# A change to a kernel

A Trainium2 kernel in raw Bass. Each change is traced through the code before it is run; then its result is given, and at the end why.

## The inputs

From the reference program:

~~~python
D_MODEL = 1024
BATCH = 1
SEQ = 256
DEPTH = 1
A_HEADS = 4
A_HEAD_DIM = 128
A_WIDTH = A_HEADS * A_HEAD_DIM
A_CHUNK = 128
B_WIDTH = 512
B_KERNEL = 31
C_HEADS = 8
C_NOPE = 64
C_ROPE = 32
C_QK_DIM = C_NOPE + C_ROPE
C_VDIM = 64
C_Q_RANK = 384
C_KV_RANK = 256
Q_BLOCK = 128
ROPE_THETA = 10000.0
N_BRANCHES = 3
N_EXPERTS = 16
EXPERT_FF = 1536
CAPACITY_FACTOR = 2
EPS = 1e-6
IN_SIZES = (
    A_WIDTH,
    A_WIDTH,
    A_WIDTH,
    A_WIDTH,
    4 * A_HEADS,
    2 * B_WIDTH,
    C_Q_RANK,
    C_KV_RANK,
    C_ROPE,
    N_BRANCHES * D_MODEL,
)
IN_WIDTH = int(sum(IN_SIZES))
IN_OFFSETS = tuple(int(o) for o in np.cumsum(IN_SIZES)[:-1])
GDN_HEADS = 4
GDN_DK = 128
GDN_DV = 128
HG_HEADS = 4
HG_DK = 128
HG_DV = 128
GDN_QK = GDN_HEADS * GDN_DK
GDN_V = GDN_HEADS * GDN_DV
HG_K = HG_HEADS * HG_DK
HG_V = HG_HEADS * HG_DV
D_MIX = GDN_V + HG_V
D_IN = 2 * GDN_QK + 2 * GDN_V + 2 * GDN_HEADS + 2 * HG_K + 2 * HG_V
CONV_K = 4
CHUNK = 64
N_EXPERTS_2 = 64
TOP_K = 8
def setup_inputs(seed=0):
    out = dict(first_inputs(seed))
    for name, value in second_inputs(seed + 1).items():
        if name != "x":
            out[name + "_2"] = value
    return out
def setup_inputs(seed=0):
    import zlib
    import numpy as np
    out = dict(_drawn_inputs(seed))
    spreads = {}
    factors = {'conv_ln_b': 8.355,
     'cq_norm_g': 6.627,
     'ckv_norm_g': 3.955,
     'q_norm_g': 7.836,
     'k_norm_g': 4.671,
     'norm1_w_2': 3.488,
     'gdn_norm_w_2': 23.901,
     'hg_lb_2': 4.297,
     'hg_norm_w_2': 21.193,
     'final_norm_w_2': 8.706,
     'a_norm_g': 7.57,
     'conv_b': 5.151,
     'conv_ln_g': 8.0,
     'ffn_norm_g': 5.501,
     'norm2_w_2': 7.29,
     'router_bias_2': 5.324}
    for name, (base, spread) in spreads.items():
        noise = np.random.default_rng([zlib.crc32(name.encode()), seed]).standard_normal(out[name].shape)
        drawn = base * np.exp(spread * noise) if base else spread * noise
        out[name] = __import__('jax').numpy.asarray(drawn.astype(out[name].dtype))
    for name, factor in factors.items():
        out[name] = (out[name] * factor).astype(out[name].dtype)
    return out
~~~

## The kernel

This version passes the check below. Parts that the changes do not touch are left out, as marked.

~~~python
from contextlib import ExitStack
import numpy as np
import concourse.bass as bass
from concourse import mybir
from concourse.alu_op_type import AluOpType as ALU
F32 = mybir.dt.float32
F32R = mybir.dt.float32r
ACT = mybir.ActivationFunctionType
AX = mybir.AxisListType
P = 128
S = 256
TT = S // P
D = 1024
KD = D // P
# ... lines 15 to 23 left out
def slot_of(n):
    if n < N_MIX1:
        return n % MIX1_SLOTS
    if n in ASIDE:
        return SLOTS + ASIDE.index(n)
# ... lines 29 to 40 left out
AH, AD = 4, 128
# ... lines 42 to 44 left out
E1, FF, CAP = 16, 1536, 32
GH, HH = 4, 4
CONV2 = 4
E2, DE, NG2, TOPG, TOPK = 64, 256, 8, 4, 8
ROUTE_SCALE = 2.5
LEVELS = 7
# ... lines 51 to 63 stand in the diff
    out = wide[:2]
    for i in range(14):
        out += [mixed[i], wide[i + 2]]
    return out + mixed[14:]
GROUPS = slot_groups()
N_GROUPS = len(GROUPS)
# ... lines 70 to 74 left out
VEC = dict(mix_g=8, conv_w=124, conv_b=4, ln_g=4, ln_b=4, a_g=4, cq_g=3, ckv_g=2, qn_g=96, kn_g=96,
           b_i=1, b_f=1, ffn_g=8, router=128, c=8, b_ada=48, n1w=8, conv2_w=48, a_log=1, dt=1, og=8,
           lb0=4, lb1=4, n2w=8, router2=512, rbias=64)
CST = dict(ident=128, ones=128, eps=1, row=1, tri=128, mmask=768, levels=LEVELS * 128, iota=32, gbefore=64,
# ... lines 79 to 88 left out
def build(nc, x_in, stream_in, experts_in, vec_in, cst_in, finw_in, out, order, e1_groups=E1 // 4):
    ctx = ExitStack()
    with ctx:
# ... lines 92 to 94 left out
        def sem(name):
            if name not in sems:
                sems[name] = ctx.enter_context(nc.semaphore(name))
            return sems[name]
# ... lines 99 to 105 left out
        xnT = sb("xnT", KD * S).ap().rearrange("p (k s) -> p k s", k=KD)
# ... lines 107 to 112 left out
        bank = [ctx.enter_context(nc.psum_tensor(f"bank{i}", [P, 512], F32)).ap() for i in range(8)]
# ... lines 114 to 116 left out
        def C(name, a=0, b=None):
            lo, hi = COFF[name]
            return cst[:, lo + a:(hi if b is None else lo + b)]
        ident, ones, tri = C("ident"), C("ones"), C("tri")
        def cols(base, at, *dims):
            n = int(np.prod(dims))
            v = base[:, at:at + n]
            if len(dims) == 2:
                v = v.rearrange("p (a b) -> p a b", a=dims[0])
            if len(dims) == 3:
                v = v.rearrange("p (a b c) -> p a b c", a=dims[0], b=dims[1])
            if len(dims) == 4:
                v = v.rearrange("p (a b c d) -> p a b c d", a=dims[0], b=dims[1], c=dims[2])
            return v
        def spread(v, n):
            return v.unsqueeze(2).to_broadcast([v.shape[0], v.shape[1], n])
        def repeated(v, n):
            return v.unsqueeze(1).to_broadcast([v.shape[0], n, v.shape[1]])
# ... lines 135 to 137 left out
        numbers = ctx.enter_context(nc.sbuf_tensor("numbers", [P, 2 * P], mybir.dt.uint32)).ap()
# ... lines 139 to 158 left out
            def mark(self, ins):
                ins.then_inc(self.s, 1)
                self.n += 1
                return self.n
            def settle(self, n=None):
                self.eng.wait_ge(self.s, self.n if n is None else n)
            def link(self, ins):
                self.mark(ins)
                self.settle()
        landed = [sem(f"landed{i}") for i in range(SLOTS)] + [sem("landed_extra")] * EXTRA
        piece_used = sem("piece_used")
# ... lines 170 to 227 left out
        ones_row = C("ones", 0, 1).to_broadcast([P, S])
# ... lines 229 to 307 left out
        hid2 = [work[:, w0 + DE * i:w0 + DE * (i + 1)] for i in range(2)]
        w0 += 2 * DE
        hid2T = [cols(work, w0 + DE * i, 2, P) for i in range(2)]
# ... lines 311 to 313 left out
        posT, gateT = work[0:E2, w0:w0 + S], work[0:E2, w0 + S:w0 + 2 * S]
# ... lines 315 to 319 left out
        mask2 = cols(work, w0, TT, E2)
# ... lines 321 to 323 left out
        keys, taken = work[:, w0:w0 + E2], work[:, w0 + E2:w0 + 2 * E2]
        w0 += 2 * E2
        NS = N_EXPERT_SLOTS
        slot_key, slot_owner, slot_left, slot_is = (work[:, w0 + NS * i:w0 + NS * (i + 1)] for i in range(4))
        w0 += 4 * NS
        place, slot_gate = cols(work, w0, TT, NS), cols(work, w0 + TT * NS, TT, NS)
# ... lines 330 to 333 left out
        owner, fetched = numbers[:, 0:NS], numbers[:, NS:2 * NS]
        H_BANK, Y_BANK, T_BANK, G_BANK = bank[0:4]
        y_acc = [[bank[4 + 2 * t + half] for half in range(2)] for t in range(TT)]
# ... lines 337 to 340 left out
        score, sel, msel, chosen = (cols(work, r0 + 128 * i, TT, E2) for i in range(4))
# ... lines 342 to 349 left out
        def _(pe):
# ... lines 351 to 355 left out
            def release(ins, name=None):
                ins.then_inc(piece_used, 1)
# ... lines 358 to 705 left out
            def gate_up(n, it, e, i):
# ... lines 707 to 717 left out
                for p in range(12):
# ... lines 719 to 725 left out
                    last.then_inc(piece_used, 1)
# ... lines 727 to 734 left out
            def down(n, it, e, j):
                pe.wait_ge(sem("hiddenT_ready"), e + 1)
                for q in range(6):
# ... lines 738 to 745 left out
                    last.then_inc(piece_used, 1)
# ... lines 747 to 792 left out
            def weighted_keys(n):
                if n:
                    pe.wait_ge(sem("level_ready"), n)
                kk, qq = (hk, hq) if n == 0 else (hK, hQ)
# ... lines 797 to 962 left out
            for g in range(4):
                ps = fill(f"gate_rows{g}")
                for i in range(4):
                    j = 32 + 4 * g + i
                    last = pe.matmul(ps[:, i * P:(i + 1) * P], modc[:, j:j + 1].to_broadcast([P, P]), ident,
# ... lines 968 to 984 left out
            for k in range(KD):
                j = k % 2
                last = pe.matmul(ps[E2 * j:E2 * (j + 1), 0:S], V("router2", k * E2, (k + 1) * E2), xnT[:, k, :],
# ... lines 988 to 991 left out
            for t in range(TT):
                last = pe.matmul(ps[:, t * E2:(t + 1) * E2], logit2_parts[:, t * P:(t + 1) * P], by_expert2,
                                 start=True, stop=True)
            complete(last, "router2")
            drain_banks()
            first2 = len(order)
            def next_piece(n):
# ... lines 999 to 1049 stand in the diff
                if g < N_GROUPS:
                    n = len(GROUPS[g][1])
                    ups[g] = [[at + part * n + i for i in range(n)] for part in range(2)]
                    at += 2 * n
                if g:
                    n = len(GROUPS[g - 1][1])
                    downs[g - 1] = [at + i for i in range(n)]
                    at += n
            def gather(b, q, out_):
                pe.wait_ge(sem("onehot2_ready"), b + 1)
                for kk in range(2):
                    k = 2 * q + kk
                    for t in range(TT):
                        for part in (x_high, x_low):
                            last = pe.matmul(out_[:, kk * S:(kk + 1) * S], part[:, t, k * P:(k + 1) * P],
                                             onehot2[b % 2][:, t, :], start=(t == 0 and part is x_high),
                                             stop=(t == TT - 1 and part is x_low))
                last.then_inc(sem("gathered"), 1)
            def turn_weighted(g):
                pe.wait_ge(sem("weighted2_ready"), g + 1)
                for t in range(TT):
                    last = pe.transpose(T_BANK[:, S + t * P:S + (t + 1) * P], weighted2[g % 2][:, t, :], ident)
                return last
            def gate_up2(g):
                width, slots = GROUPS[g]
                pe.wait_ge(sem("xg2_by_act"), 2 * (g // 2 + 1))
                pe.wait_ge(sem("xg2_by_dve"), 2 * (g // 2 + 1))
                for part in range(2):
                    w = [cols(next_piece(n), 0, 4, 2 * DE) for n in ups[g][part]]
                    for kk in range(4):
                        k = 4 * part + kk
                        for i in range(len(slots)):
                            c = P * (g % 2) + width * i
                            last = pe.matmul(H_BANK[width * i:width * (i + 1), :], xg2[g // 2 % 2][:, k, c:c + width],
                                             w[i][:, kk, :], start=(k == 0), stop=(k == KD - 1))
                            if kk == 3:
                                last.then_inc(piece_used, 1)
            def down2(g, half):
                width, slots = GROUPS[g]
                w = [cols(next_piece(n), 0, 2, D) for n in downs[g]]
                for f in range(2):
                    for i in range(len(slots)):
                        last = pe.matmul(Y_BANK[width * i:width * (i + 1), :],
                                         hid2T[g % 2][:, f, width * i:width * (i + 1)],
                                         w[i][:, f, half * 512:(half + 1) * 512], start=(f == 0), stop=(f == 1))
                        if f and half:
                            last.then_inc(piece_used, 1)
                if half == 0:
                    last.then_inc(sem("y_full"), 1)
            def scatter(g):
                pe.wait_ge(sem("oneT_ready"), g + 1)
                for half in range(2):
                    pe.wait_ge(sem("y_low_ready"), 2 * g + half + 1)
                    for t in range(TT):
                        for y in (y_high, y_low):
                            last = pe.matmul(y_acc[t][half], oneT[g % 3][:, t, :], y[:, half * 512:(half + 1) * 512],
# ... lines 1106 to 1148 stand in the diff
            def inverse_root(out_, in_, n):
                steps.link(act.activation(out_, in_, ACT.Ln, scale=1.0 / n,
                                          bias=C("eps")[0:in_.shape[0]]))
                return act.activation(out_, out_, ACT.Exp, scale=-0.5)
            def square_sums(n, updates=0):
                for t in range(TT):
# ... lines 1155 to 1159 left out
                inverse_root(rstd, sq_sum, D).then_inc(sem("rstd_ready"), 1)
# ... lines 1161 to 1177 left out
            inverse_root(rstd, sq_sum, D).then_inc(sem("rstd_ready"), 1)
# ... lines 1179 to 1181 left out
            for k in range(4, KD):
                ins = act.activation(xnT[:, k, 0:P], held("xT01")[:, (k - 4) * P:(k - 3) * P], ACT.Copy,
                                     scale=V("mix_g", k, k + 1))
            ins.then_inc(emptied("xT01"), 1)
            def mix_high(i):
                if i < len(by_parts):
                    n = order.index(by_parts[i])
                    act.wait_ge(landed[slot_of(n)], 16 * landings(n))
                    if i >= 3:
                        act.wait_ge(piece_used, order.index(by_parts[i - 3]) + 1)
# ... lines 1192 to 1195 left out
            act.activation(x1_high, xnT, ACT.Copy).then_inc(sem("factor_high"), 1)
# ... lines 1197 to 1377 left out
            for q in range(2, 4):
                act.wait_ge(piece_used, order.index(f"wo{q - 2}") + 1)
# ... lines 1380 to 1387 left out
            inverse_root(rstd, sq_sum, D).then_inc(sem("rstd_ready"), 1)
# ... lines 1389 to 1409 left out
            def gate_of(it, j):
                done = first1 + 12 if j == 0 else it * 72 + (first1 + 6 + 18 * j)
                act.wait_ge(piece_used, done)
# ... lines 1413 to 1416 left out
            def outputs_of(it, last_group):
                act.wait_ge(piece_used, it * 72 + (first1 + (72 if last_group else 84)))
# ... lines 1419 to 1443 left out
            def read(name, out_, width=512, func=ACT.Copy, **kw):
                act.wait_ge(*full(name))
                n = out_.shape[0]
                act.activation(out_, held(name)[0:n, 0:width], func, **kw).then_inc(emptied(name), 1)
# ... lines 1448 to 1471 left out
            def split2_high(i):
                n = order.index(by_parts2[i])
                act.wait_ge(landed[slot_of(n)], 16 * landings(n))
                if i >= 2:
                    act.wait_ge(piece_used, order.index(by_parts2[i - 2]) + 1)
                act.activation(part2_high[i % 2], ring[slot_of(n)].ap(), ACT.Copy).then_inc(sem("w_high"), 1)
            act.wait_ge(sem("xnT_ready"), 4)
            act.activation(x2_high, xnT, ACT.Copy).then_inc(sem("factor_high"), 1)
# ... lines 1480 to 1576 left out
            for n in range(1, LEVELS):
# ... lines 1578 to 1596 left out
                else:
                    for i in {4: [0], 5: [1], 6: [2, 3]}[n]:
                        act.wait_ge(piece_used, N_PIECES + i - SLOTS + 1)
# ... lines 1600 to 1614 left out
            first2 = order.index("sha")
# ... lines 1616 to 1625 left out
            modulated_rest("xW")
            tokens2_high(1)
            act.preload_act_table_set("sigmoid_and_others")
            act.wait_ge(*full("router2"))
            act.activation(wide(score), held("router2")[:, 0:TT * E2],
                           ACT.Sigmoid).then_inc(emptied("router2"), 1)
# ... lines 1632 to 1648 stand in the diff
                    k = 2 * q + i
                    ins = act.activation(xg2[b % 2][:, k, :], in_[:, i * S:(i + 1) * S], ACT.Identity,
                                         scale=scol1[:, k:k + 1], bias=modc[:, 16 + k:17 + k])
                ins.then_inc(sem("xg2_by_act"), 1)
            def gates_of(g):
                act.activation(gate_junk, T_BANK[:, S:2 * S], ACT.Copy,
                               accum_out=place_gate[:, g:g + 1]).then_inc(sem("place_gate_ready"), 1)
            def y_of(g, half):
                act.wait_ge(sem("y_full") if half == 0 else piece_used,
                            g + 1 if half == 0 else first2 + 3 + used_after_down(g))
                if g:
# ... lines 1660 to 1667 stand in the diff
                b, q = g // 2 + 1, 2 * (g % 2)
                if g < N_GROUPS:
                    act.wait_ge(piece_used, first2 + 3 + used_after_up(g))
# ... lines 1671 to 1685 stand in the diff
            for t in range(TT):
                act.wait_ge(sem("x_updated"), 2 * TT + t + 1)
                steps.link(act.activation(xn_t[:, t, :], x_t[:, t, :], ACT.Square,
                                          accum_out=sq_sum[:, t:t + 1]))
                inverse_root(rstd[:, t:t + 1], sq_sum[:, t:t + 1], D).then_inc(sem("rstd_ready"), 1)
        @block.vector
        def _(dve):
            steps = Steps(dve, sem("vector_steps"))
            tt, ts, stt = dve.tensor_tensor, dve.tensor_scalar, dve.scalar_tensor_tensor
# ... lines 1695 to 1701 left out
            def scale_x(n):
                dve.wait_ge(sem("rstd_ready"), n)
                for t in range(TT):
                    ts(xn_t[:, t, :], x_t[:, t, :], rstd[:, t:t + 1], None, ALU.mult).then_inc(sem("x_normed"), 1)
            scale_x(1)
            for t, half in ((0, 0), (1, 0), (1, 1)):
                dve.wait_ge(*full(f"xT{t}{half}"))
                tt(xnT[:, 4 * half:4 * half + 4, t * P:(t + 1) * P], cols(held(f"xT{t}{half}"), 0, 4, P),
# ... lines 1710 to 1712 left out
            by_32 = ident.rearrange("p (a b) -> p a b", b=32)[:, :, 0]
            dve.tensor_reduce(quarters, by_32, AX.X, ALU.add).then_inc(sem("c_ready"), 1)
            dve.wait_ge(sem("factor_high"), 1)
            tt(x1_low, xnT, x1_high, ALU.subtract).then_inc(sem("factor_low"), 1)
            def mix_rest(i):
                n = order.index(by_parts[i])
                dve.wait_ge(sem("w_high"), i + 1)
                tt(ring_r[slot_of(n)].ap(), ring[slot_of(n)].ap(), part_high[i % 3],
                   ALU.subtract).then_inc(sem("w_rest"), 1)
# ... lines 1722 to 1727 left out
            stt(rows[4], rows[1], -1.0, rows[1], ALU.mult, ALU.max).then_inc(sem("forget_abs"), 1)
# ... lines 1729 to 1911 left out
            def factor_low(name, low, whole, high):
                dve.wait_ge(sem("factor_high"), split_factor(name))
                tt(low, whole, high, ALU.subtract).then_inc(sem("factor_low"), 1)
# ... lines 1915 to 1917 left out
            def weights_rest(name, high):
                n = order.index(name)
                dve.wait_ge(sem("w_high"), split_weights(name))
                tt(ring_r[slot_of(n)].ap(), ring[slot_of(n)].ap(), high, ALU.subtract).then_inc(sem("w_rest"), 1)
# ... lines 1922 to 1963 left out
            def tokens_low(t):
                dve.wait_ge(sem("xn_high_ready"), t + 1)
                stt(xn_low[:, t, :], x_t[:, t, :], rstd[:, t:t + 1], xn_high[:, t, :], ALU.mult,
                    ALU.subtract).then_inc(sem("xn_low_ready"), 1)
# ... lines 1968 to 2010 left out
            def hiddenT_of(it, j):
                dve.wait_ge(sem("hidden_turned"), it * 4 + (j + 1))
                dve.wait_ge(piece_used, it * 72 + (first1 + 12 + 18 * (j - 1)))
# ... lines 2014 to 2051 left out
            tt(lb, V("lb0"), V("lb1"), ALU.subtract).then_inc(sem("lb_diff"), 1)
# ... lines 2053 to 2063 left out
            ts(oml, lb, -1.0, 1.0, ALU.mult, ALU.add).then_inc(sem("oml_ready"), 1)
            dve.wait_ge(*was_emptied("rows2"))
            stt(grow[2], grow[1], -1.0, grow[1], ALU.mult, ALU.max).then_inc(sem("decay_abs"), 1)
# ... lines 2067 to 2108 left out
            def add_level(n):
                for i in range(2):
                    dve.wait_ge(*full(f"hl{n}{i}"))
                    at = AT[:, 4 * i:4 * i + 4, :]
                    mask = ident if n == 0 else C("levels", (n - 2) * P, (n - 1) * P)
# ... lines 2114 to 2182 left out
            for h in range(GH):
                dve.wait_ge(*full(f"kk{h}"))
# ... lines 2185 to 2188 left out
                dve.nop().then_inc(emptied(f"kk{h}"), 1)
# ... lines 2190 to 2194 left out
            for i in range(2):
                h4 = slice(4 * i, 4 * i + 4)
                steps.settle()
                tt(Ui[:, h4, :], repeated(ident, 4), Lm[:, h4, :], ALU.subtract).then_inc(sem("U_ready"), 1)
            dve.wait_ge(sem("U_ready"), 2)
            for n in range(1, LEVELS):
# ... lines 2201 to 2210 left out
                if n < LEVELS - 1:
                    for i in range(2):
                        h4 = slice(4 * i, 4 * i + 4)
                        dve.wait_ge(*full(f"TX{n}{i}"))
                        tt(Ti[:, h4, :], Ti[:, h4, :], cols(held(f"TX{n}{i}"), 0, 4, P),
                           ALU.subtract).then_inc(emptied(f"TX{n}{i}"), 1)
# ... lines 2217 to 2255 left out
            for t in range(TT):
# ... lines 2257 to 2269 left out
                tt(oT2a_low[:, t], oT2a[:, t], oT2a_high[:, t], ALU.subtract).then_inc(sem("factor_low"), 1)
            first2 = order.index("sha")
# ... lines 2272 to 2286 left out
            def tokens2_low(t):
                dve.wait_ge(sem("x_high_ready"), t + 1)
                tt(x_low[:, t, :], xn_t[:, t, :], x_high[:, t, :], ALU.subtract).then_inc(sem("x_low_ready"), 1)
# ... lines 2290 to 2303 left out
            steps.link(tt(cmpb, other, own, ALU.is_equal))
            before = C("gbefore").rearrange("p (a b) -> p a b", a=NG2)
# ... lines 2306 to 2310 left out
            steps.link(ts(rank, rank, TOPG - 0.5, None, ALU.is_lt))
# ... lines 2312 to 2314 left out
            steps.link(ts(rank, rank, -1.0, 1e30, ALU.add, ALU.mult))
            steps.link(tt(by_group(msel), by_group(msel), in_group, ALU.add))
            for t in range(TT):
                steps.link(dve.max(top8[:, t, :], msel[:, t, :]))
                steps.link(dve.match_replace(chosen[:, t, :], top8[:, t, :], msel[:, t, :], -3e30))
            ts(wide(mask2), wide(chosen), -2e30, None, ALU.is_lt).then_inc(sem("routed"), 1)
            dve.wait_ge(sem("routed"), ROUTED["mask"])
            steps.link(tt(chosen, mask2, score, ALU.mult))
            steps.link(dve.tensor_reduce(wsum, chosen, AX.X, ALU.add))
            steps.link(dve.reciprocal(wsum, wsum))
            for t in range(TT):
                steps.mark(ts(chosen[:, t, :], chosen[:, t, :], wsum[:, t:t + 1], ROUTE_SCALE, ALU.mult,
                              ALU.mult))
            steps.settle()
            dve.nop().then_inc(sem("routed"), 1)
            dve.wait_ge(sem("tabled"), TABLED["counts"])
            stt(keys, T_BANK[:, 0:E2], float(E2), last_first, ALU.mult,
                ALU.add).then_inc(sem("routed"), 1)
            dve.wait_ge(sem("routed"), ROUTED["keys"])
            def shared_hidden(t):
# ... lines 2335 to 2369 stand in the diff
            def onehot_of(b):
                for g in (2 * b, 2 * b + 1):
                    width, slots = GROUPS[g]
                    n, s0 = len(slots), slots[0]
                    for t in range(TT):
                        out_ = onehot2[b % 2][:, t, P * (g % 2):P * (g % 2 + 1)]
                        if n == 2:
                            ins = tt(out_.rearrange("p (s c) -> p s c", s=n), repeated(count_up[:, 0:width], n),
                                     spread(place[:, t, s0:s0 + n], width), ALU.is_equal)
                        else:
                            count = count_up[:, 0:width].unsqueeze(1).unsqueeze(1).to_broadcast([P, 2, 2, width])
                            ins = tt(out_.rearrange("p (a s c) -> p a s c", a=2, s=2), count,
                                     of_mixed(place, t, s0, width), ALU.is_equal)
                ins.then_inc(sem("onehot2_ready"), 1)
            def weighted_of(g):
# ... lines 2385 to 2391 stand in the diff
                        ins = tt(weighted2[g % 2][:, t, :].rearrange("p (s c) -> p s c", s=n),
                                 in_.rearrange("p (s c) -> p s c", s=n),
                                 spread(slot_gate[:, t, s0:s0 + n], width), ALU.mult)
                    else:
                        ins = tt(weighted2[g % 2][:, t, :].rearrange("p (a s c) -> p a s c", a=2, s=2),
                                 in_.rearrange("p (a s c) -> p a s c", a=2, s=2),
                                 of_mixed(slot_gate, t, s0, width), ALU.mult)
                ins.then_inc(sem("weighted2_ready"), 1)
            def evacuate(b, q, in_):
                dve.wait_ge(sem("gathered"), 4 * b + q + 1)
                for i in range(2):
                    k = 2 * q + i
                    ins = ts(xg2[b % 2][:, k, :], in_[:, i * S:(i + 1) * S], scol1[:, k:k + 1],
                             modc[:, 16 + k:17 + k], ALU.mult, ALU.add)
                ins.then_inc(sem("xg2_by_dve"), 1)
            def oneT_of(g):
                dve.wait_ge(sem("place_gate_ready"), g + 1)
                if g:
                    dve.wait_ge(sem("hiddenT2_ready"), TT + g)
                if g >= 3:
                    dve.wait_ge(sem("scattered2"), g - 2)
                ts(oneT[g % 3], cols(T_BANK, S, TT, P), 0.0, None, ALU.is_gt).then_inc(sem("oneT_ready"), 1)
            def y_rest_of(g, half):
# ... lines 2415 to 2426 stand in the diff
                if g < N_GROUPS:
                    dve.wait_ge(sem("silu2"), TT + g + 1)
                    dve.wait_ge(sem("place_gate_ready"), g + 1)
                    if g > 1:
                        dve.wait_ge(sem("turned2"), TT + g)
                    stt(hid2[g % 2], silu2[g % 2], place_gate[:, g:g + 1], H_BANK[:, DE:2 * DE], ALU.mult,
# ... lines 2433 to 2443 stand in the diff
                if g + 2 < N_GROUPS:
                    weighted_of(g + 2)
            dve.wait_ge(sem("scattered2"), N_GROUPS)
            for t in range(TT):
                for n in range(2):
                    v, y = x_t[:, t, n * 512:(n + 1) * 512], ytmp[n]
                    steps.link(tt(y, y_acc[t][n], gmod[:, D + n * 512:D + (n + 1) * 512], ALU.mult))
# ... lines 2451 to 2453 left out
            for t in range(TT):
                dve.wait_ge(sem("rstd_ready"), 4 + t + 1)
                stt(xn_t[:, t, :], x_t[:, t, :], rstd[:, t:t + 1], finw, ALU.mult,
                    ALU.mult).then_inc(sem("out_ready"), 1)
        @block.gpsimd
        def _(pool):
            for k in range(KD):
                pool.wait_ge(*was_emptied(f"xg_first{k}"))
            first1 = order.index("e0gu0")
            def load_tokens(it, j):
                pool.wait_ge(piece_used, it * 72 + max(first1 + 6 + 18 * (j - 2), first1 + 12 if j == 2 else 1))
# ... lines 2465 to 2500 left out
        def _(sp):
# ... lines 2502 to 2506 left out
            for n in range(N_MIX1):
                if n == MIX1_SLOTS:
                    sp.dma_start(cst[:, CN_FIRST:], cst_in[:, CN_FIRST:]).then_inc(constants_landed, 16)
                if n >= MIX1_SLOTS:
                    sp.wait_ge(piece_used, n + 1 - MIX1_SLOTS)
                sp.dma_start(ring[slot_of(n)].ap(), stream_in[n]).then_inc(landed[slot_of(n)], 16)
            landing = [n for n in range(N_MIX1, n_pieces) if n not in ASIDE]
            for m, n in enumerate(landing[:SLOTS]):
                if m < 5:
                    sp.wait_ge(piece_used, N_MIX1 - 9 + m + 1)
                elif m < 8:
                    sp.wait_ge(sem("merged_ready"), 4)
                else:
                    sp.wait_ge(piece_used, N_MIX1 - 4 + (m - 8) + 1)
# ... lines 2521 to 2527 left out
            for m, n in enumerate(landing[SLOTS:3 * SLOTS]):
                sp.wait_ge(piece_used, landing[m] + 1)
                sp.dma_start(ring[slot_of(n)].ap(), stream_in[n]).then_inc(landed[slot_of(n)], 16)
            full_rounds = len(landing) // SLOTS
            with sp.Fori(3, full_rounds) as i:
                for m in range(SLOTS):
                    sp.wait_ge(piece_used, i * SLOTS + (N_MIX1 + EXTRA + m + 1 - SLOTS))
                    sp.dma_start(ring[LATER[m]].ap(), stream_in[i * SLOTS + (N_MIX1 + EXTRA + m)]
                                 ).then_inc(landed[LATER[m]], 16)
            for n in range(N_MIX1 + EXTRA + full_rounds * SLOTS, n_pieces):
                sp.wait_ge(piece_used, n + 1 - SLOTS)
                sp.dma_start(ring[slot_of(n)].ap(), stream_in[n]).then_inc(landed[slot_of(n)], 16)
            def expert_piece(n, s, part):
                e = sp.value_load(fetched[0:1, s:s + 1], min_val=0, max_val=2 * E2 - 1)
                sp.wait_ge(piece_used, n + 1 - SLOTS)
                sp.dma_start(ring[slot_of(n)].ap(), experts_in[(e % E2) * 3 + part],
                             cond=e < E2).then_inc(landed[slot_of(n)], 16)
            sp.wait_ge(piece_used, order.index("wp1") + 1)
            stages = 0
            n = n_pieces
            for g in range(N_GROUPS + 1):
                if g < N_GROUPS:
                    slots = GROUPS[g][1]
# ... lines 2551 to 2576 left out
    def put_k(name, w, width=S):
# ... lines 2578 to 2595 left out
    for half in range(2):
# ... lines 2597 to 2604 left out
        for half in range(2):
# ... lines 2606 to 2670 left out
def constants():
# ... lines 2672 to 2676 left out
    mask = np.concatenate([tri, one, tri, tri.T, one, tri.T], 1) * f(AD ** -0.5)
# ... lines 2678 to 2682 left out
    vals = dict(ident=np.eye(P, dtype=f), ones=one, tri=tri, mmask=mask, levels=np.concatenate(levels, 1),
# ... lines 2684 to 2686 left out
                row=i.astype(f).reshape(P, 1))
# ... lines 2688 to 2715 left out
~~~

## The check

Each version is built for the chip and then run in the instruction-level simulator with its race detector on. The run must end, and the outputs must be finite and agree with the reference within bounds. A version can fail by a data race, a semaphore race, a deadlock, NaN or inf, wrong values, a read of memory that it has not written, or a refusal by the build. The simulator fills memory that was never written with NaN and refuses most reads of bytes that still belong to an earlier tile.

## Change 1, to the kernel above

~~~diff
--- before.py
+++ after.py
@@ -51,13 +51,14 @@
 WIDTHS = [P // 2] * 4 + [P // 4] * 8
 N_EXPERT_SLOTS = 8 * len(WIDTHS)
 KNOWN = [8, 32, N_EXPERT_SLOTS]
+NF = KNOWN[0]
 FAR = 512.0
 WP_ORDER = (2, 3, 0, 1)
 NORMED = dict(xT=0, xV=1, xW=2)
 GATES_BY_ACT = dict(decay_rate=1, lb=2, keep=3, query=4, log_keep=5, decay_log=6)
 BRANCHES = dict(conv_done=1, heads_roped=2, memory_normed=3, conv_out=4)
-ROUTED = dict(mask=1, gates=2, keys=3, slots=4)
-TABLED = dict(counts=1, mask=2, gates=3, places=4, slot_gates=5)
+ROUTED = dict(mask=1, gates=2, keys=3, first_slots=4, slots=5)
+TABLED = dict(counts=1, mask=2, gates=3, first_places=4, first_gates=5, places=6, slot_gates=7)
 def slot_groups():
     wide = [(P // 2, [2 * i, 2 * i + 1]) for i in range(16)]
     mixed = [(P // 4, [32 + 2 * i, 33 + 2 * i, 64 + 2 * i, 65 + 2 * i]) for i in range(16)]
@@ -999,51 +1000,40 @@
                 pe.wait_ge(landed[slot_of(n)], 16 * landings(n))
                 return ring[slot_of(n)].ap()
             order.extend(["sha", "shb", "shd"])
-            for part in range(2):
-                w = cols(next_piece(first2 + part), 0, 4, 2 * DE)
-                for t in range(TT):
-                    for kk in range(4):
-                        k = 4 * part + kk
-                        last = pe.matmul((H_BANK, Y_BANK)[t], xnT[:, k, t * P:(t + 1) * P], w[:, kk, :],
-                                         start=(k == 0), stop=(k == KD - 1))
-                    if part and t == 0:
-                        last.then_inc(sem("shared_up"), 1)
-                last.then_inc(piece_used, 1)
-                if part == 0:
-                    pe.wait_ge(sem("routed"), ROUTED["mask"])
-                    for t in range(TT):
-                        last = pe.matmul(T_BANK[:, 0:E2], ones, mask2[:, t, :], start=(t == 0), stop=(t == TT - 1))
-                    last.then_inc(sem("tabled"), 1)
-                    for t in range(TT):
-                        last = pe.transpose(G_BANK[0:E2, t * P:(t + 1) * P], mask2[:, t, :], ident)
-                    last.then_inc(sem("tabled"), 1)
+            def shared_up(part, w, t, first, last):
+                for kk in range(first, last):
+                    k = 4 * part + kk
+                    ins = pe.matmul((H_BANK, Y_BANK)[t], xnT[:, k, t * P:(t + 1) * P], w[:, kk, :],
+                                    start=(k == 0), stop=(k == KD - 1))
+                return ins
+            def tables(pos_out, gate_out, first, last):
+                for v, ps in ((posT, pos_out), (gateT, gate_out)):
+                    for u in range(TT):
+                        table = pe.matmul(ps[:, u, :], v[:, u * P:(u + 1) * P], slot_is[0:E2, first:last],
+                                          start=True, stop=True)
+                    table.then_inc(sem("tabled"), 1)
+            w = cols(next_piece(first2), 0, 4, 2 * DE)
+            for t in range(TT):
+                last = shared_up(0, w, t, 0, 4)
+            last.then_inc(piece_used, 1)
+            pe.wait_ge(sem("routed"), ROUTED["mask"])
+            for t in range(TT):
+                last = pe.matmul(T_BANK[:, 0:E2], ones, mask2[:, t, :], start=(t == 0), stop=(t == TT - 1))
+            last.then_inc(sem("tabled"), 1)
+            for t in range(TT):
+                last = pe.transpose(G_BANK[0:E2, t * P:(t + 1) * P], mask2[:, t, :], ident)
+            last.then_inc(sem("tabled"), 1)
             pe.wait_ge(sem("routed"), ROUTED["gates"])
             for t in range(TT):
-                last = pe.transpose(G_BANK[0:E2, S + t * P:S + (t + 1) * P], chosen[:, t, :], ident)
+                last = pe.transpose(y_acc[0][0][0:E2, t * P:(t + 1) * P], chosen[:, t, :], ident)
             last.then_inc(sem("tabled"), 1)
-            pe.wait_ge(sem("routed"), ROUTED["keys"])
-            for t in range(TT):
-                pe.wait_ge(sem("hidden2_ready"), t + 1)
-                for f in range(2):
-                    last = pe.transpose(T_BANK[:, t * DE + f * P:t * DE + (f + 1) * P],
-                                        hid2[t][:, f * P:(f + 1) * P], ident)
-            last.then_inc(sem("turned2"), TT)
-            w = cols(next_piece(first2 + 2), 0, 2, D)
-            for t in range(TT):
-                pe.wait_ge(sem("hiddenT2_ready"), t + 1)
-                for half in range(2):
-                    for f in range(2):
-                        last = pe.matmul(y_acc[t][half], hid2T[t][:, f, :], w[:, f, half * 512:(half + 1) * 512],
-                                         start=(f == 0), stop=False)
-                if t == 0:
-                    pe.wait_ge(sem("routed"), ROUTED["slots"])
-                    pe.wait_ge(sem("hiddenT2_ready"), TT)
-                    for v, ps in ((posT, G_BANK), (gateT, T_BANK)):
-                        for u in range(TT):
-                            table = pe.matmul(ps[:, u * NS:(u + 1) * NS], v[:, u * P:(u + 1) * P], slot_is[0:E2],
-                                              start=True, stop=True)
-                        table.then_inc(sem("tabled"), 1)
-            last.then_inc(piece_used, 1)
+            w = cols(next_piece(first2 + 1), 0, 4, 2 * DE)
+            shared_up(1, w, 0, 0, 4).then_inc(sem("shared_up"), 1)
+            shared_up(1, w, 1, 0, 2)
+            pe.wait_ge(sem("routed"), ROUTED["first_slots"])
+            pe.wait_ge(sem("slot_gate_ready"), 1)
+            tables(cols(T_BANK, E2, TT, NF), cols(y_acc[0][1], 0, TT, NF), 0, NF)
+            shared_up(1, w, 1, 2, 4).then_inc(piece_used, 1)
             ups, downs = {}, {}
             at = first2 + 3
             for g in range(N_GROUPS + 1):
@@ -1106,43 +1096,73 @@
                                              start=False, stop=(g == N_GROUPS - 1 and y is y_low))
                 last.then_inc(sem("scattered2"), 1)
             pe.wait_ge(sem("x_low_ready"), TT)
-            for q in range(4):
-                if q >= 2:
-                    pe.wait_ge(sem("xg2_by_act" if q == 2 else "xg2_by_dve"), 1)
-                gather(0, q, G_BANK if q % 2 == 0 else Y_BANK)
+            gather(0, 0, G_BANK)
+            pe.wait_ge(sem("slot_gate_ready"), 2)
+            for t in range(TT):
+                pe.wait_ge(sem("hidden2_ready"), t + 1)
+                for f in range(2):
+                    last = pe.transpose(T_BANK[:, t * DE + f * P:t * DE + (f + 1) * P],
+                                        hid2[t][:, f * P:(f + 1) * P], ident)
+            last.then_inc(sem("turned2"), TT)
+            gather(0, 1, Y_BANK)
+            pe.wait_ge(sem("xg2_by_act"), 1)
+            gather(0, 2, G_BANK)
+            pe.wait_ge(sem("xg2_by_dve"), 1)
+            gather(0, 3, Y_BANK)
+            w = cols(next_piece(first2 + 2), 0, 2, D)
+            for t in range(TT):
+                pe.wait_ge(sem("hiddenT2_ready"), t + 1)
+                for half in range(2):
+                    for f in range(2):
+                        last = pe.matmul(y_acc[t][half], hid2T[t][:, f, :], w[:, f, half * 512:(half + 1) * 512],
+                                         start=(f == 0), stop=False)
+            last.then_inc(piece_used, 1)
             turn_weighted(0).then_inc(sem("turned2"), 1)
-            for g in range(N_GROUPS + 1):
+            def turn_group(g):
+                pe.wait_ge(sem("hidden2_ready"), TT + g + 1)
+                pe.wait_ge(sem("oneT_ready"), g + 1)
+                if g:
+                    pe.wait_ge(sem("hiddenT2_ready"), TT + g)
+                for f in range(2):
+                    last = pe.transpose(T_BANK[:, f * P:(f + 1) * P], hid2[g % 2][:, f * P:(f + 1) * P], ident)
+                if g + 1 < N_GROUPS:
+                    last = turn_weighted(g + 1)
+                last.then_inc(sem("turned2"), 1)
+            def gather_behind(b, q):
+                if q % 2 == 0:
+                    pe.wait_ge(sem("xg2_by_dve"), 2 * b + q // 2)
+                else:
+                    pe.wait_ge(sem("xg2_by_act"), 2 * b + q // 2 + 1)
+                gather(b, q, G_BANK)
+            gate_up2(0)
+            pe.wait_ge(sem("routed"), ROUTED["slots"])
+            tables(cols(G_BANK, 0, TT, NS - NF), cols(Y_BANK, 0, TT, NS - NF), NF, NS)
+            turn_group(0)
+            for g in range(1, N_GROUPS + 1):
                 b, q = g // 2 + 1, 2 * (g % 2)
                 if g < N_GROUPS:
-                    if g:
-                        pe.wait_ge(sem("hidden2_ready"), TT + g)
+                    pe.wait_ge(sem("hidden2_ready"), TT + g)
                     gate_up2(g)
-                if g:
-                    pe.wait_ge(sem("hiddenT2_ready"), TT + g)
-                    if g > 1:
-                        pe.wait_ge(sem("y_low_ready"), 2 * (g - 1))
-                    down2(g - 1, 0)
+                if g == 1:
+                    pe.wait_ge(sem("slot_gate_ready"), 3)
+                    gather_behind(1, 0)
+                pe.wait_ge(sem("hiddenT2_ready"), TT + g)
+                if g > 1:
+                    pe.wait_ge(sem("y_low_ready"), 2 * (g - 1))
+                down2(g - 1, 0)
+                if g == 1:
+                    gather_behind(1, 1)
+                elif 2 * b < N_GROUPS:
+                    gather_behind(b, q)
+                if g < N_GROUPS:
+                    turn_group(g)
+                if g == 1:
+                    gather_behind(1, 2)
+                pe.wait_ge(sem("y_low_ready"), 2 * g - 1)
+                down2(g - 1, 1)
                 if 2 * b < N_GROUPS:
-                    pe.wait_ge(sem("xg2_by_dve"), 2 * b + q // 2)
-                    gather(b, q, G_BANK)
-                if g < N_GROUPS:
-                    pe.wait_ge(sem("hidden2_ready"), TT + g + 1)
-                    pe.wait_ge(sem("oneT_ready"), g + 1)
-                    if g:
-                        pe.wait_ge(sem("hiddenT2_ready"), TT + g)
-                    for f in range(2):
-                        last = pe.transpose(T_BANK[:, f * P:(f + 1) * P], hid2[g % 2][:, f * P:(f + 1) * P], ident)
-                    if g + 1 < N_GROUPS:
-                        last = turn_weighted(g + 1)
-                    last.then_inc(sem("turned2"), 1)
-                if g:
-                    pe.wait_ge(sem("y_low_ready"), 2 * g - 1)
-                    down2(g - 1, 1)
-                if 2 * b < N_GROUPS:
-                    pe.wait_ge(sem("xg2_by_act"), 2 * b + q // 2 + 1)
-                    gather(b, q + 1, G_BANK)
-                if g:
-                    scatter(g - 1)
+                    gather_behind(b, q + 1)
+                scatter(g - 1)
         @block.scalar
         def _(act):
             steps = Steps(act, sem("scalar_steps"))
@@ -1632,17 +1652,17 @@
             act.wait_ge(*was_emptied("router2"))
             act.nop().then_inc(sem("scores_ready"), 1)
             act.preload_act_table_set("silu_and_others")
-            for t in range(TT):
-                if t == 0:
-                    act.wait_ge(sem("shared_up"), 1)
-                else:
-                    act.wait_ge(piece_used, first2 + 2)
+            act.wait_ge(sem("tabled"), TABLED["gates"])
+            act.activation(gateT, y_acc[0][0][0:E2, 0:S], ACT.Copy).then_inc(sem("slot_gate_ready"), 1)
+            def shared_silu(t):
                 act.activation(silu2[t], (H_BANK, Y_BANK)[t][:, 0:DE], ACT.Silu).then_inc(sem("silu2"), 1)
-            for t in range(TT):
-                act.wait_ge(sem("turned2"), TT)
-                act.activation(hid2T[t], cols(T_BANK, t * DE, 2, P), ACT.Copy).then_inc(sem("hiddenT2_ready"), 1)
-            act.wait_ge(sem("tabled"), TABLED["slot_gates"])
-            act.activation(slot_gate, cols(T_BANK, 0, TT, NS), ACT.Copy).then_inc(sem("slot_gate_ready"), 1)
+            act.wait_ge(sem("shared_up"), 1)
+            shared_silu(0)
+            act.wait_ge(sem("tabled"), TABLED["first_gates"])
+            act.activation(slot_gate[:, :, 0:NF], cols(y_acc[0][1], 0, TT, NF),
+                           ACT.Copy).then_inc(sem("slot_gate_ready"), 1)
+            act.wait_ge(piece_used, first2 + 2)
+            shared_silu(1)
             def evacuate(b, q, in_):
                 act.wait_ge(sem("gathered"), 4 * b + q + 1)
                 for i in range(2):
@@ -1660,8 +1680,11 @@
                     act.wait_ge(sem("scattered2"), g)
                 act.activation(y_high[:, half * 512:(half + 1) * 512], Y_BANK,
                                ACT.Copy).then_inc(sem("y_high_ready"), 1)
-            for q in (0, 2):
-                evacuate(0, q, G_BANK)
+            evacuate(0, 0, G_BANK)
+            act.wait_ge(sem("turned2"), TT)
+            for t in range(TT):
+                act.activation(hid2T[t], cols(T_BANK, t * DE, 2, P), ACT.Copy).then_inc(sem("hiddenT2_ready"), 1)
+            evacuate(0, 2, G_BANK)
             act.wait_ge(sem("turned2"), TT + 1)
             gates_of(0)
             for g in range(N_GROUPS + 1):
@@ -1671,15 +1694,23 @@
                     if g > 1:
                         act.wait_ge(sem("hidden2_ready"), TT + g - 1)
                     act.activation(silu2[g % 2], H_BANK[:, 0:DE], ACT.Silu).then_inc(sem("silu2"), 1)
+                if g == 0:
+                    act.wait_ge(sem("tabled"), TABLED["slot_gates"])
+                    act.activation(slot_gate[:, :, NF:], cols(Y_BANK, 0, TT, NS - NF),
+                                   ACT.Copy).then_inc(sem("slot_gate_ready"), 1)
+                if g == 1:
+                    evacuate(1, 0, G_BANK)
                 if g:
                     y_of(g - 1, 0)
-                if 2 * b < N_GROUPS:
+                if g > 1 and 2 * b < N_GROUPS:
                     evacuate(b, q, G_BANK)
                 if g < N_GROUPS:
                     act.wait_ge(sem("turned2"), TT + g + 2)
                     act.activation(hid2T[g % 2], cols(T_BANK, 0, 2, P), ACT.Copy).then_inc(sem("hiddenT2_ready"), 1)
                     if g + 1 < N_GROUPS:
                         gates_of(g + 1)
+                if g == 1:
+                    evacuate(1, 2, G_BANK)
                 if g:
                     y_of(g - 1, 1)
             act.preload_act_table_set("natural_log_exp_and_others")
@@ -2335,35 +2366,26 @@
                 dve.wait_ge(sem("silu2"), t + 1)
                 tt(hid2[t], silu2[t], (H_BANK, Y_BANK)[t][:, DE:2 * DE],
                    ALU.mult).then_inc(sem("hidden2_ready"), 1)
-            def positions():
-                dve.wait_ge(sem("tabled"), TABLED["gates"])
-                steps.link(dve.tensor_tensor_scan(posT, ones_row[0:E2], G_BANK[0:E2, 0:S], 0.0, ALU.mult, ALU.add))
-                steps.mark(stt(posT, G_BANK[0:E2, 0:S], -FAR, posT, ALU.mult, ALU.add))
-                steps.mark(dve.tensor_copy(gateT, G_BANK[0:E2, S:2 * S]))
+            def take(i):
+                top = slot_key[:, 8 * i:8 * i + 8]
+                steps.link(dve.max(top, keys))
+                steps.link(ts(taken, keys, top[:, 7:8], float(E2 * WIDTHS[i]), ALU.is_ge, ALU.mult))
+                steps.link(tt(keys, keys, taken, ALU.subtract))
             def fetch(stage):
                 a, b = ([0] + KNOWN)[stage], KNOWN[stage]
+                steps.mark(ts(owner[:, a:b], slot_key[:, a:b], float(2 ** 16), None, ALU.add))
                 steps.link(ts(taken[:, 0:b - a], slot_key[:, a:b], float(E2), float(E2), ALU.is_lt, ALU.mult))
-                dve.wait_ge(sem("owners_found"), b // 8)
+                steps.link(ts(owner[:, a:b], owner[:, a:b], E2 - 1, E2 - 1, ALU.bitwise_and, ALU.bitwise_xor))
                 tt(fetched[:, a:b], taken[:, 0:b - a], owner[:, a:b], ALU.add).then_inc(sem("owners_known"), 1)
-            for i, width in enumerate(WIDTHS):
-                top = slot_key[:, 8 * i:8 * i + 8]
-                steps.link(dve.max(top, keys))
-                dve.max_index(owner[:, 8 * i:8 * i + 8], top, keys).then_inc(sem("owners_found"), 1)
-                steps.link(ts(taken, keys, top[:, 7:8], float(E2 * width), ALU.is_ge, ALU.mult))
-                dve.wait_ge(sem("owners_found"), i + 1)
-                steps.link(tt(keys, keys, taken, ALU.subtract))
-                if 8 * (i + 1) in KNOWN:
-                    fetch(KNOWN.index(8 * (i + 1)))
-                if i in (6, 8):
-                    shared_hidden((i - 6) // 2)
-            steps.link(dve.tensor_copy(slot_owner, owner))
-            positions()
-            steps.mark(ts(slot_is, slot_owner, C("row"), None, ALU.is_equal))
-            steps.link(tt(slot_left, slot_key, slot_owner, ALU.add))
-            dve.nop().then_inc(sem("routed"), 1)
-            steps.link(ts(slot_left, slot_left, 1.0 / E2, 1.0 - FAR - (E2 - 1.0) / E2, ALU.mult, ALU.add))
-            dve.wait_ge(sem("tabled"), TABLED["places"])
-            steps.link(tt(place, repeated(slot_left, TT), cols(G_BANK, 0, TT, NS), ALU.subtract))
+            def slots_of(a, b):
+                steps.link(dve.tensor_copy(slot_owner[:, a:b], owner[:, a:b]))
+                steps.mark(ts(slot_is[:, a:b], slot_owner[:, a:b], C("row"), None, ALU.is_equal))
+                steps.link(tt(slot_left[:, a:b], slot_key[:, a:b], slot_owner[:, a:b], ALU.add))
+                dve.nop().then_inc(sem("routed"), 1)
+                steps.link(ts(slot_left[:, a:b], slot_left[:, a:b], 1.0 / E2, 1.0 - FAR - (E2 - 1.0) / E2,
+                              ALU.mult, ALU.add))
+            def places_of(a, b, in_):
+                steps.link(tt(place[:, :, a:b], repeated(slot_left[:, a:b], TT), in_, ALU.subtract))
             def of_mixed(v, t, s0, width):
                 halves = v[:, t, P // 4:].rearrange("p (a s) -> p a s", a=2)
                 return halves[:, :, s0 - 32:s0 - 30].unsqueeze(3).to_broadcast([P, 2, 2, width])
@@ -2385,7 +2407,7 @@
                 width, slots = GROUPS[g]
                 n, s0 = len(slots), slots[0]
                 dve.wait_ge(sem("onehot2_ready"), g // 2 + 1)
-                dve.wait_ge(sem("slot_gate_ready"), 1)
+                dve.wait_ge(sem("slot_gate_ready"), 2 if g < 2 else 3)
                 for t in range(TT):
                     in_ = onehot2[g // 2 % 2][:, t, P * (g % 2):P * (g % 2 + 1)]
                     if n == 2:
@@ -2415,12 +2437,31 @@
                 dve.wait_ge(sem("y_high_ready"), 2 * g + half + 1)
                 c = slice(half * 512, (half + 1) * 512)
                 tt(y_low[:, c], Y_BANK, y_high[:, c], ALU.subtract).then_inc(sem("y_low_ready"), 1)
+            take(0)
+            fetch(0)
+            dve.wait_ge(sem("tabled"), TABLED["mask"])
+            steps.link(dve.tensor_tensor_scan(posT, ones_row[0:E2], G_BANK[0:E2, 0:S], 0.0, ALU.mult, ALU.add))
+            steps.mark(stt(posT, G_BANK[0:E2, 0:S], -FAR, posT, ALU.mult, ALU.add))
+            slots_of(0, NF)
+            take(1)
+            dve.wait_ge(sem("tabled"), TABLED["first_places"])
+            places_of(0, NF, cols(T_BANK, E2, TT, NF))
             onehot_of(0)
+            shared_hidden(0)
+            take(2)
+            shared_hidden(1)
+            take(3)
+            fetch(1)
             weighted_of(0)
             evacuate(0, 1, Y_BANK)
+            for i in (4, 5):
+                take(i)
+            evacuate(0, 3, Y_BANK)
             weighted_of(1)
-            evacuate(0, 3, Y_BANK)
-            onehot_of(1)
+            for i in range(6, len(WIDTHS)):
+                take(i)
+            fetch(2)
+            slots_of(NF, NS)
             oneT_of(0)
             for g in range(N_GROUPS + 1):
                 b, q = g // 2 + 1, 2 * (g % 2)
@@ -2433,11 +2474,17 @@
                         ALU.mult).then_inc(sem("hidden2_ready"), 1)
                 if g:
                     y_rest_of(g - 1, 0)
+                if g == 1:
+                    evacuate(1, 1, G_BANK)
                 if g + 1 < N_GROUPS:
                     oneT_of(g + 1)
+                if g == 0:
+                    dve.wait_ge(sem("tabled"), TABLED["places"])
+                    places_of(NF, NS, cols(G_BANK, 0, TT, NS - NF))
+                    onehot_of(1)
                 if g:
                     y_rest_of(g - 1, 1)
-                if 2 * b < N_GROUPS:
+                if g and 2 * b < N_GROUPS:
                     evacuate(b, q + 1, G_BANK)
                 if g % 2 and 2 * (b + 1) < N_GROUPS:
                     onehot_of(b + 1)
~~~

### Trace

1. Hunks, in order.
- Constants: `NF` = 8; `routed` now counts to 5, `tabled` to 7.
- PE shared expert: gate transposes go to bank 4 (`y_acc[0][0]`); first tables go to `T_BANK[:, 64:80]` and bank 5, in the middle of Y_BANK's accumulation.
- PE loop: `hid2` transposes move among the block-0 gathers and shared down behind them; second tables (88 slots) go to G_BANK and Y_BANK; all four gathers of block 1 move to g=1.
- ACT: writes `gateT`, and `slot_gate` in two parts; `slot_gate_ready` counts to 3; `hid2T` copies and `evacuate(1, 0/2)` move.
- DVE: `max_index` and `owners_found` go; `owner` comes from key bits; `take`, `slots_of`, `places_of` are split; `weighted_of` waits for 2 or 3; `onehot_of(1)` and `evacuate(1, 1)` move.

2. Counts. `tabled` is raised only by PE: counts 1, mask 2, gates 3, first `tables` 4 and 5, second `tables` 6 and 7. `routed` is raised only by DVE: mask 1, nop 2, keys 3, `slots_of(0, NF)` 4, `slots_of(NF, NS)` 5. `slot_gate_ready` is raised only by ACT: `gateT` 1, first gates 2, rest 3. All match the two dicts and the new waits.

3. Does the bit form give the owner? `keys` = count·64 + `last_first`. The line `1.0 - FAR - (E2 - 1.0) / E2` applied to `slot_key + slot_owner` fits `last_first` = 63 − index; its definition is left out. Each take subtracts a multiple of 64, in total at most 4·4096 + 8·2048 = 32768, so key + 65536 stays positive and below 2^24. Then (v & 63) ^ 63 = index. Count 40, expert 5: key 2618, v = 68154, low bits 58, xor gives 5. Both ops are bitwise on uint32 SBUF; the Trainium skill's page on DVE scalar operands says an immediate in that mode is a raw bit pattern, which an integer 63 fits. The `mark` on the add is settled by the next `steps.link`. `taken[:, 0:b - a]` reaches 64 columns at stage 2, exactly its width.

4. `taken` after `fetch`. The final `tt(fetched…)` reads `taken` unlinked. The next writer is `ts(taken, …)` in `take`, behind `steps.link(dve.max(top, keys))`. The Trainium skill's PSUM page gives VectorE a strict FIFO queue, and the link waits for a later instruction to complete before the write issues.

5. Banks 4 and 5. They are written after `drain_banks()`. ACT reads bank 4 at `tabled` 3 and bank 5 at `tabled` 5. The next writer is shared down, behind `slot_gate_ready` 2, with `start=(f == 0)` clearing the bits, so the table data does not enter `y_acc`.

6. First tables. PE waits `routed` 4 and `slot_gate_ready` 1. `posT` is marked, then settled by the link on `tensor_copy` in `slots_of`; `slot_is[:, 0:8]` is settled by the link before the nop. DVE's read of `T_BANK[:, 0:64]` ended at `routed` 3, so the removed `ROUTED["keys"]` wait is covered by 4. Does `start=True` break Y_BANK's open group? It clears banks 2 and 5 only; Y_BANK is bank 1, and k = 6, 7 still accumulate.

7. T_BANK next. `places_of(0, NF)` reads it at `tabled` 4, linked before `onehot_of(0)`. The `hid2` transposes follow `gather(0, 0)`, which waits `onehot2_ready` 1. ACT copies columns 0:512 at `turned2` 2; `turn_weighted(0)` overwrites 256:512 only after `hiddenT2_ready` 2. Block 0 is groups 0 and 1, slots 0 to 3, inside the written `place[:, :, 0:8]` and `slot_gate[:, :, 0:8]`.

8. Block 0 gathers. G_BANK's mask was read by the scan and `stt` before `routed` 4. `gather(0, 1, Y_BANK)` follows `hidden2_ready` 2, so ACT's silu and DVE's `shared_hidden(1)` are done with Y_BANK. `gather(0, 2)` waits `xg2_by_act` 1, `gather(0, 3)` waits `xg2_by_dve` 1. A cycle? `shared_hidden(1)` needs `silu2` 2, which needs `piece_used` first2+2, raised before `gather(0, 0)`. None forms.

9. Second tables. `gate_up2(0)` waits both `xg2` semaphores at 2, freeing G_BANK and Y_BANK; 2·88 = 176 columns fit one bank. `routed` 5 comes before `oneT_of(0)` and depends only on `gathered` 4. `fetch(2)` runs there too, so all three `owners_known` increments arrive without any expert piece; the SP waits on them are left out.

10. g=0. ACT: silu (`silu2` 3), Y_BANK copy at `tabled` 7 (`slot_gate_ready` 3), wait `turned2` 4. PE `turn_group(0)` needs `hidden2_ready` 3, `oneT_ready` 1, `weighted2_ready` 2, all produced by DVE without later PE work. DVE: `oneT_of(1)`, `places_of` on G_BANK at `tabled` 6, `onehot_of(1)`, then `weighted_of(2)` at `slot_gate_ready` 3. Group 2 uses slots 32, 33, 64, 65, all written by then.

11. g=1 (b=1, q=2).
- `gather_behind(1, 0)` waits `onehot2_ready` 2, which follows the linked G_BANK read; `gathered` 5.
- `down2(0, 0)` writes Y_BANK after `slot_gate_ready` 3.
- `(1, 1)` waits `xg2_by_act` 3, from ACT's `evacuate(1, 0)` placed before `y_of(0, 0)`.
- `(1, 2)` waits `xg2_by_dve` 3, from `evacuate(1, 1)` placed before `oneT_of(2)`; `turn_group(1)` has already raised `turned2` to 5.
- `(1, 3)` waits `xg2_by_act` 4, from `evacuate(1, 2)` placed before `y_of(0, 1)`; DVE's `evacuate(1, 3)` makes `xg2_by_dve` 4.
Each G_BANK write follows the previous reader's increment.

12. Later trips. g=2: `gate_up2(2)` needs 4 and 4, met; `gather_behind(2, 0)` needs `xg2_by_dve` 4 and `onehot2_ready` 3, from `onehot_of(2)` at DVE's g=1. g=29 gathers (15, 2) and (15, 3); g=30 to 32 gather nothing; g=32 waits `hiddenT2_ready` 34, runs `down2(31, ·)` and `scatter(31)`. `piece_used` still rises in the order sha, shb, shd, ups, downs.

13. Lifetimes. `onehot2[0]` is now written while PE may still read `xnT` for k = 6, 7, and `posT`/`gateT` must last until after `gate_up2(0)`. The lines placing `onehot2`, `weighted2` and `xg2` are left out, so overlap cannot be tested.

14. Weighing. No printed line gives a race, a cycle or a read of unwritten bytes. The riskiest new access is `gather_behind(1, 0)` overwriting G_BANK after `places_of(NF, NS, …)`, closed by `pe.wait_ge(sem("onehot2_ready"), b + 1)`. What stays open is unseen buffer placement and the builder's handling of the integer immediates. The version is expected to pass.

Verdict before the run: it passes the check (chance of passing: 70 in 100).

### Result

The version passed the check. It also gave the right result on a Trainium2 chip.

## Why change 1 passed

A near version failed with a data race:

~~~text
PsumBankConflict: PSUM bank conflict (core 0): DVE READ(bank3) and the earlier PE WRITE(bank3) both use PSUM bank 3, partitions 0-31, and nothing orders them: the earlier instruction is PE instruction #3822 and engine DVE is only synchronized with PE instructions through #3820.
Prior Instruction I-4485 :  PE Matmult out=[dt.float32@bank3_set+384:[[512, 64], [1, 128]]] in=[dt.float32@cst_set:[[2210, 128], [1, 128]], dt.float32@work_set+14528:[[16500, 128], [1, 64]]] start_tensor_calc=True stop_tensor_calc=True is_transpose=True tile_size=(128, 64) tile_position=(0, 0)  update:S[tabled]++1
[cut]
~~~

From that version to this one (the hunks that bear on the fault; 4 others are left out):

~~~diff
--- before.py
+++ after.py
@@ -1026,5 +1026,5 @@
             pe.wait_ge(sem("routed"), ROUTED["gates"])
             for t in range(TT):
-                last = pe.transpose(G_BANK[0:E2, S + t * P:S + (t + 1) * P], chosen[:, t, :], ident)
+                last = pe.transpose(y_acc[0][0][0:E2, t * P:(t + 1) * P], chosen[:, t, :], ident)
             last.then_inc(sem("tabled"), 1)
             w = cols(next_piece(first2 + 1), 0, 4, 2 * DE)
@@ -1654,5 +1654,5 @@
             act.preload_act_table_set("silu_and_others")
             act.wait_ge(sem("tabled"), TABLED["gates"])
-            act.activation(gateT, G_BANK[0:E2, S:2 * S], ACT.Copy).then_inc(sem("slot_gate_ready"), 1)
+            act.activation(gateT, y_acc[0][0][0:E2, 0:S], ACT.Copy).then_inc(sem("slot_gate_ready"), 1)
             def shared_silu(t):
                 act.activation(silu2[t], (H_BANK, Y_BANK)[t][:, 0:DE], ACT.Silu).then_inc(sem("silu2"), 1)
~~~

The change splits the mask and position reads and the gate reads between two engines at different `tabled` counts: DVE reads at 2, 4 and 6, ACT at 3, 5 and 7. The Trainium skill's page "PSUM — Partial Sum Buffer" gives the rule: two engines on one bank and quadrant collide even on disjoint columns, so the guard goes by bank, and on trn2 a collision raises an error and gives readers wrong data.

The near version put the gate transposes in `G_BANK[0:E2, S + t * P:S + (t + 1) * P]`. The message names a PE transpose at `bank3_set+384`, which is S + P, the t = 1 gate transpose that raises `tabled` to 3. DVE waits only for `TABLED["mask"]` = 2, so nothing orders it after that write. The DVE reader is cut from the message; it is likely the `tensor_tensor_scan` on `G_BANK[0:E2, 0:S]`. In the original kernel `positions()` waited for `TABLED["gates"]` before reading G_BANK, which covered both transposes.

This version writes the gates to `y_acc[0][0]`, bank 4, where ACT reads them at `tabled` 3. PE next writes G_BANK in `gather(0, 0)`, after `routed` 4. The gate tables go likewise to `y_acc[0][1]` and Y_BANK, away from DVE's reads of T_BANK at 4 and G_BANK at 6. Where the near version put those tables is not printed.

The trace in hindsight. One detail of step 1 is false: only gathers (1, 0) and (1, 1) move to g=1, from g=0; (1, 2) and (1, 3) already ran at g=1. It does not bear on the result. Steps 1, 5 and 10 decided it: they placed the gate tables in banks 4, 5 and Y_BANK with ACT as reader, apart from DVE's reads. The trace never posed the shared-bank question outright; step 8 checked the G_BANK scan against the block 0 gathers without noting that this suffices only because the gate transposes left that bank, and step 14 named `gather_behind(1, 0)` as riskiest rather than the early scan at `tabled` 2. Step 3 rested on the left-out `last_first`, step 9 on the left-out SP waits, step 13 on left-out buffer placement. The simulator pass settles the placement doubt for the checker; the right result on the chip settles the key bits and the integer immediates for these inputs.

To carry over. When a change lowers the semaphore count that a PSUM reader waits for, or splits the reads of one bank between ScalarE and VectorE, list every TensorE write and every other engine's read of that same bank and quadrant that can fall after the awaited count. Disjoint columns do not separate them.
